# A change to a kernel

A Trainium2 kernel in raw Bass. Each change is traced through the code before it is run; then its result is given, and at the end why.

## The inputs

From the reference program:

~~~python
D_MODEL = 1024
BATCH = 1
SEQ = 512
DEPTH = 2
DEC_BATCH = 8
DEC_SEQ = 4
PAST_LEN = 2048
PAGE_SIZE = 128
HEAD_DIM = 64
EPS = 1e-6
ROPE_THETA = 10000.0
NEG_INF = -1e30
BIG = 1e9
FOX_HEADS = 8
FOX_WIDTH = FOX_HEADS * HEAD_DIM
FOX_QBLOCK = 128
FOX_GATE_BIAS = 4.0
POOL_WINDOWS = (2, 4, 8, 16)
POOL_GROUPS = len(POOL_WINDOWS)
POOL_WIDTH = D_MODEL - FOX_WIDTH
POOL_GROUP_CH = POOL_WIDTH // POOL_GROUPS
POOL_BUF = max(POOL_WINDOWS) - 1
AB_IN = 3 * FOX_WIDTH + FOX_HEADS + POOL_WIDTH
NSA_HEADS = D_MODEL // HEAD_DIM
NSA_KV_HEADS = 4
NSA_KV_WIDTH = NSA_KV_HEADS * HEAD_DIM
NSA_BRANCHES = 3
NSA_IN = NSA_HEADS * HEAD_DIM + 6 * NSA_KV_WIDTH + NSA_BRANCHES * NSA_HEADS
CMP_BLOCK = 32
CMP_STRIDE = 16
CMP_HIDDEN = 256
SEL_BLOCK = 64
SEL_TOPK = 16
WINDOW = 512
NSA_QBLOCK = 32
D_FF = ((8 * D_MODEL + 3 * 256 - 1) // (3 * 256)) * 256
N_AB = (DEPTH + 1) // 2
N_NSA = DEPTH // 2
kernel_name = 'fox_pool_nsa_adaln_decoder_step'
~~~

The reference program's inputs, by name, type and shape:

~~~text
x_prompt: float32 [1, 512, 1024]
x_sample: float32 [8, 4, 1024]
cache_fox_k: float32 [1, 160, 128, 8, 64]
cache_fox_v: float32 [1, 160, 128, 8, 64]
cache_fox_logf: float32 [1, 160, 128, 8]
state_pool: float32 [1, 8, 15, 512]
cache_nsa_kc: float32 [1, 160, 128, 4, 64]
cache_nsa_vc: float32 [1, 160, 128, 4, 64]
cache_nsa_ks: float32 [1, 160, 128, 4, 64]
cache_nsa_vs: float32 [1, 160, 128, 4, 64]
state_nsa_kw: float32 [1, 8, 512, 4, 64]
state_nsa_vw: float32 [1, 8, 512, 4, 64]
page_table: int32 [8, 16]
c_prompt: float32 [1, 1024]
c_sample: float32 [8, 1024]
w_mod: float32 [2, 1024, 6144]
b_mod: float32 [2, 6144]
norm_mix: float32 [2, 1024]
norm_ffn: float32 [2, 1024]
w_up: float32 [2, 1024, 5632]
w_down: float32 [2, 2816, 1024]
ab_w_in: float32 [1, 1024, 2056]
ab_b_fgate: float32 [1, 8]
ab_q_norm: float32 [1, 64]
ab_k_norm: float32 [1, 64]
ab_pool_map: float32 [1, 4, 128, 128]
ab_pool_scale: float32 [1, 512]
ab_w_out: float32 [1, 1024, 1024]
nsa_w_in: float32 [1, 1024, 2608]
nsa_b_gate: float32 [1, 48]
nsa_q_norm: float32 [1, 64]
nsa_k_norm: float32 [1, 3, 64]
nsa_cmp_pos_k: float32 [1, 32, 64]
nsa_cmp_w1_k: float32 [1, 2048, 256]
nsa_cmp_w2_k: float32 [1, 256, 64]
nsa_cmp_pos_v: float32 [1, 32, 64]
nsa_cmp_w1_v: float32 [1, 2048, 256]
nsa_cmp_w2_v: float32 [1, 256, 64]
nsa_w_out: float32 [1, 1024, 1024]
~~~

## The kernel

This version passes the check below. Parts that the changes do not touch are left out, as marked.

~~~python
from contextlib import ExitStack, contextmanager
import numpy as np
import concourse.bass as bass
from concourse import mybir
F32 = mybir.dt.float32
I32 = mybir.dt.int32
U32 = mybir.dt.uint32
F32R = mybir.dt.float32r
ALU = mybir.AluOpType
ACT = mybir.ActivationFunctionType
AX = mybir.AxisListType
ds = bass.ds
P = 128
D = 1024
KD = D // P
TP = 512
NB = 8
TS = 4
NS = NB * TS
NT = TP + NS
HALF = NT // 2
PT_TILES = TP // P
PAST = 2048
PAGE = 128
HD = 64
EPS = 1e-6
NEG = -1e30
BIG = 1e9
TINY = 2.0 ** -126
FH = 8
DFF = 2816
KF = DFF // P
NSA_BR = 3
STRIDE = 16
CPP = PAGE // STRIDE
RUN = 16
NCMP = PAST // STRIDE - 1
NCMP_P = TP // STRIDE - 1
NSEL = PAST // 64 + 1
POOLW = (2, 4, 8, 16)
SCALE = HD ** -0.5
# ... lines 42 to 47 stand in the diff
class Chain:
    def __init__(self, engine, semaphore):
        self.engine, self.semaphore = engine, semaphore
    def __call__(self, instruction):
        instruction.then_inc(self.semaphore, 1)
        self.engine.wait_ge(self.semaphore, 1)
        self.engine.sem_clear(self.semaphore)
class Kernel:
# ... lines 56 to 66 left out
            def sb(name, shape, dt=F32):
                return held.enter_context(nc.sbuf_tensor(f"{name}_{number}", shape, dt))
            def sem(name):
                made.append(held.enter_context(nc.semaphore(f"{name}_{number}")))
                return made[-1]
# ... lines 72 to 77 left out
            def _(pool):
                if drain:
                    pool.dma_reset(range(min(s.num for s in semaphores), max(s.num for s in semaphores) + 1))
                for s in semaphores:
                    pool.sem_clear(s)
    def keep(self, name, shape, dt=F32):
        return self.top.enter_context(self.nc.sbuf_tensor(name, shape, dt))
    def setup(self):
        nc, i = self.nc, self.i
        self.ps = self.top.enter_context(nc.psum_tensor("ps", [P, 8, 512], F32))
        ps = self.ps
# ... lines 89 to 93 left out
        self.ident, self.bd, self.rot, self.after, self.dmask = (part(P) for _ in range(5))
        self.cos, self.sin = part(NT), part(NT)
        self.rcount = part(4 * RUN).rearrange("p (g n) -> p g n", g=4)
        self.ones = part(P)
        self.cmask = part(PT_TILES * NCMP_P).rearrange("p (i c) -> p i c", i=PT_TILES)
        self.cvalid = part(1)
        self.overlap = part(NSEL)
        self.sel8 = part(NS)
        self.pmod = part(1)
        self.VT = self.keep("VT", [P, P])
        self.CT = self.keep("CT", [P, 82])
        self.X = self.keep("X", [P, KD, NT])
        self.H = self.keep("H", [P, KD, NT])
# ... lines 107 to 113 stand in the diff
            XR = sb("XR", [P, 5, D])
            PG, PF = sb("PG", [P, NB], I32), sb("PF", [P, 3, NB])
            vec_in, x_in, c_in, pg_in = sem("vec_in"), sem("x_in"), sem("c_in"), sem("pg_in")
            silu, tr, xev, dc = sem("silu"), sem("tr"), sem("xev"), sem("dc")
            n_vec = 15
            with nc.Block() as block:
                @block.sync
                def _(sp):
                    sp.dma_start(self.pages[:, :], i["page_table"].rearrange("(o b) n -> o (b n)", o=1)).then_inc(vec_in, 16)
                    sp.dma_start(CN[:, :], i["const"][:, 0:CONST]).then_inc(c_in, 16)
# ... lines 124 to 131 left out
                    for n, gain in enumerate(gains):
                        sp.dma_start(R2[76 + n:77 + n, :].rearrange("o (e d) -> o e d", e=2),
                                     gain.unsqueeze(1).to_broadcast([1, 2, HD])).then_inc(vec_in, 16)
# ... lines 135 to 137 left out
                def _(pool):
                    pool.dma_start(PG[:, :], i["page_table_t"].unsqueeze(1).to_broadcast([P // CPP, CPP, NB])).then_inc(pg_in, 16)
                @block.scalar
                def _(act):
                    act.wait_ge(vec_in, 16 * n_vec)
                    nc.scalar.activation(R2[0:72, :], R2[0:72, :], ACT.Silu).then_inc(silu, 1)
                @block.tensor
                def _(pe):
# ... lines 146 to 158 left out
                    nc.tensor.transpose(ps[:, 0, P:P + 82], R2[:, :], self.ident[0:82, 0:82]).then_inc(tr, 1)
                @block.vector
                def _(dve):
                    link = Chain(dve, dc)
                    for k in range(KD):
                        dve.wait_ge(tr, k + 2)
                        nc.vector.tensor_copy(X[:, k, 0:TP], ps[:, 2 + k % 6, :]).then_inc(xev, 1)
# ... lines 166 to 178 left out
    def modulation(self):
        nc, i, ps = self.nc, self.i, self.ps
        SLOTS = 4
        KH = KD // 2
        rounds = 12 // SLOTS
        with self.stage() as (sb, sem):
            W = sb("Wmod", [P, SLOTS, KD, 512])
# ... lines 186 to 268 left out
    def adaln(self, l, which):
        nc, ps, X, H, mod = self.nc, self.ps, self.X, self.H, self.mod
        with self.stage() as (sb, sem):
            V, R, T = sb("V", [P, NT]), sb("R", [P, NT]), sb("T", [P, NT])
# ... lines 273 to 293 left out
                def _(pe):
                    for k in range(KD):
                        pe.wait_ge(sq, k + 1)
                        for n in range(2):
                            last = nc.tensor.matmul(ps[:, n, 0:HALF], self.ones, H[:, k, n * HALF:(n + 1) * HALF],
                                                    start=(k == 0), stop=(k == KD - 1))
                    last.then_inc(ms, 1)
# ... lines 301 to 324 left out
    def linear(self, name, w, K, blocks, x, out=None, residual=None):
        nc, ps = self.nc, self.ps
# ... lines 327 to 340 left out
            dc, x_high, x_cut = sem("dc"), sem("x_high"), sem("x_cut")
# ... lines 342 to 430 left out
        nc, ps, H = self.nc, self.ps, self.H
# ... lines 432 to 449 left out
                    def _(sp):
                        for u in range(2):
                            sp.sem_inc(free[u], 1)
                        with sp.Fori(0, KF) as c:
                            for u in range(2):
                                take(sp, free[u])
                                sp.dma_start(RAW[:, u, :, :], up[:, :, u, ds(c * P, P)]).then_inc(full[u], 16)
# ... lines 457 to 519 left out
        nc, ps, X = self.nc, self.ps, self.X
# ... lines 521 to 536 left out
                def _(dve):
                    for t in range(5):
                        w = P if t < 4 else NS
                        for half in range(2):
                            dve.wait_ge(tr, 2 * t + half + 1)
                            nc.vector.tensor_copy(Y[0:w, t, half * 512:(half + 1) * 512], ps[0:w, (2 * t + half) % 8, :]).then_inc(ev, 1)
                @block.sync
                def _(sp):
                    for t in range(4):
                        sp.wait_ge(ev, 2 * t + 2)
                        sp.dma_start(self.o["y_prompt"][0, t * P:(t + 1) * P, :], Y[:, t, :]).then_inc(st, 16)
                    sp.wait_ge(ev, 10)
                    sp.dma_start(self.o["y_sample"].rearrange("b t d -> (b t) d"), Y[0:NS, 4, :]).then_inc(st, 16)
                    sp.wait_ge(st, 80)
# ... lines 551 to 554 left out
class Mixers(Kernel):
    def head_norm(self, PT, pairs, rope):
        nc, ps = self.nc, self.ps
        with self.stage() as (sb, sem):
            SQ = sb("SQ", [P, 2, 2, NT])
            V, R, T = sb("V", [P, 2, 2, NT]), sb("R", [P, 2, 2, NT]), sb("T", [P, 2, NT])
# ... lines 561 to 627 left out
        nc, ps, o = self.nc, self.ps, self.o
# ... lines 629 to 647 left out
                def _(pe):
                    for u, (t, q) in enumerate(units):
                        w = P if t < 4 else NS
                        if u >= 8:
                            evacuated(pe, u - 7)
                        for k in range(4):
                            last = nc.tensor.transpose(ps[0:w, u % 8, k * P:(k + 1) * P], PT[:, first + 4 * q + k, t * P:t * P + w], self.ident)
                        last.then_inc(tr, 1)
                @block.scalar
                def _(act):
                    copy(act, 0)
                @block.vector
                def _(dve):
                    copy(dve, 1)
# ... lines 662 to 674 left out
        nc, ps, i, H = self.nc, self.ps, self.i, self.H
# ... lines 676 to 685 left out
                def _(sp):
                    sp.dma_start(WF[:, :, :], i["ab_w_in"][:, 2048:2056].rearrange("(k p) n -> p k n", p=P)).then_inc(w_in, 16)
                    sp.dma_start(FB[:, :], i["ab_b_fgate"].rearrange("o (h x) -> (o h) x", x=1)).then_inc(w_in, 16)
                    sp.wait_ge(ev, 1)
                    sp.dma_start(self.o["fox_logf_p"][0, 0].rearrange("(t p) h -> p t h", p=P), LT[:, 0:4, :]).then_inc(st, 16)
                    sp.dma_start(self.o["fox_logf_s"][0].rearrange("b t h -> (b t) h"), LT[0:NS, 4, :]).then_inc(st, 16)
                    sp.wait_ge(st, 32)
                @block.gpsimd
                def _(pool):
                    for b in range(NB):
                        pool.indirect_dma_start(out=G[:, b, :], out_offset=None, in_=i["cache_fox_logf"],
                                                in_offset=bass.IndirectOffsetOnAxis(ap=self.ids[:, 0, b:b + 1], axis=0)).then_inc(past[b], 16)
# ... lines 698 to 713 left out
                def _(act):
                    link = Chain(act, act_c)
                    act.wait_ge(ea, 1)
                    link(nc.scalar.activation(L[:, :], XF[:, :], ACT.Abs))
                    link(nc.scalar.activation(L[:, :], L[:, :], ACT.Exp, scale=-1.0))
                    link(nc.scalar.activation(L[:, :], L[:, :], ACT.Ln, bias=1.0))
                    act.sem_inc(ea, 1)
# ... lines 721 to 755 left out
        nc, ps, i, o, H = self.nc, self.ps, self.i, self.o, self.H
# ... lines 757 to 821 left out
class Attention(Mixers):
    def prompt_chunks(self, sems, bufs, groups, prepare, outs):
        nc, ps = self.nc, self.ps
        P3, PTB, NM, RS, Q = bufs["P3"], bufs["PTB"], bufs["NM"], bufs["RS"], bufs["Q"]
        units = [(g, i) for g in range(len(groups)) for i in range(PT_TILES)]
        N = len(units)
        SB = (0, 1, 2, 6, 7)
        DEPTH = len(SB)
        NORM, TURN, COPY, PV, OUT = 2, 3, 4, 5, 8
# ... lines 831 to 835 left out
        with nc.Block() as block:
# ... lines 837 to 849 left out
                            last = nc.tensor.matmul(ps[:, SB[n % DEPTH], 0:w], self.ones[0:FH, :], G["bias"][:, 0:w], start=False, stop=True)
                        last.then_inc(sems["scores"], 1)
# ... lines 852 to 854 left out
                        pe.wait_ge(sems["probs"], m + 1)
                        if m >= 2:
                            pe.wait_ge(sems["turned_out"], m - 1)
# ... lines 858 to 862 left out
                        last.then_inc(sems["turned"], 1)
# ... lines 864 to 869 left out
                            pe.wait_ge(sems["turned_out"], 4 * (g + 1))
# ... lines 871 to 879 left out
                            last.then_inc(sems["pv"], 1)
            @block.scalar
            def _(act):
                prepare["act"](act)
                per_chunk = len(groups) // len(outs)
                for n in range(N + COPY):
                    if n > OUT and (n - OUT) % (4 * per_chunk) == 0:
                        chunk = (n - OUT) // (4 * per_chunk) - 1
                        act.wait_ge(sems["pv"], per_chunk * (chunk + 1))
                        nc.scalar.copy(outs[chunk], ps[:, 5, :]).then_inc(sems["out"], 1)
                    if n < N:
# ... lines 891 to 894 left out
                            act.wait_ge(sems["turned"], n - DEPTH + 1)
                        nc.scalar.activation(P3[:, n % DEPTH, 0:w], ps[:, SB[n % DEPTH], 0:w], ACT.Exp, bias=NM[:, n:n + 1],
                                             accum_out=RS[:, n:n + 1]).then_inc(sems["exp"], 1)
                    if COPY <= n < N + COPY:
                        m = n - COPY
                        g, i = units[m]
                        act.wait_ge(sems["turned"], m + 1)
                        if i == 0 and g >= 2:
                            act.wait_ge(sems["pv"], g - 1)
                        if dense(g):
                            src = ps[:, 3 + m % 2, 0:(i + 1) * P].rearrange("p (j q) -> p j q", q=P)
                            nc.scalar.copy(PTB[:, g % 2, 0:i + 1, i * P:(i + 1) * P], src).then_inc(sems["turned_out"], 1)
                        else:
                            w = width(g, i)
                            nc.scalar.copy(PTB[0:w, g % 2, 0, i * P:(i + 1) * P], ps[0:w, 3 + m % 2, 0:P]).then_inc(sems["turned_out"], 1)
                act.wait_ge(sems["pv"], len(groups))
                nc.scalar.copy(outs[-1], ps[:, 5, :])
            @block.vector
            def _(dve):
                link = Chain(dve, sems["dc"])
                prepare["dve"](dve)
                for n in range(N + NORM):
                    if n >= NORM:
                        m = n - NORM
                        dve.wait_ge(sems["exp"], m + 1)
                        nc.vector.reciprocal(RS[:, m:m + 1], RS[:, m:m + 1]).then_inc(sems["shares"], 1)
# ... lines 921 to 923 left out
                    w, scores = width(g, i), ps[:, SB[n % DEPTH], :]
                    dve.wait_ge(sems["scores"], n + 1)
# ... lines 926 to 929 left out
                    nc.vector.tensor_reduce(NM[:, n:n + 1], scores[:, 0:w], AX.X, ALU.max, negate=True).then_inc(sems["max"], 1)
            @block.gpsimd
            def _(pool):
                for n, (g, i) in enumerate(units):
# ... lines 934 to 939 left out
                    last.then_inc(sems["probs"], 1)
    PROMPT_SEMS = ("prep_act", "prep_dve", "scores", "max", "exp", "shares", "probs", "turned", "turned_out", "pv", "out", "dc")
    def fox_prompt(self, PT, TOK, NC):
        nc, H = self.nc, self.H
        with self.stage() as (sb, sem):
            sems = {n: sem("fp_" + n) for n in self.PROMPT_SEMS}
            bufs = dict(P3=sb("P3", [P, 5, TP]), PTB=sb("PTB", [P, 2, PT_TILES, TP]), NM=sb("NM", [P, 16]), RS=sb("RS", [P, 16]),
                        Q=sb("Qc", [P, 2, TP]))
            K, V, B = sb("Kc", [P, 2, TP]), sb("Vc", [P, PT_TILES, 2 * P]), sb("Bc", [FH, 4, TP])
            with nc.Fori(0, 2) as c:
                def on_dve(dve):
                    if dve is not None:
                        nc.vector.tensor_copy(bufs["Q"][:, :, :], PT[:, ds(2 * c, 2), 0:TP]).then_inc(sems["prep_dve"], 1)
# ... lines 953 to 956 left out
                def on_act(act):
                    if act is not None:
                        nc.scalar.copy(K[:, :, :], PT[:, ds(4 + 2 * c, 2), 0:TP]).then_inc(sems["prep_act"], 1)
                        nc.scalar.copy(V[:, :, :], TOK[:, 0:4, ds(512 + 2 * P * c, 2 * P)]).then_inc(sems["prep_act"], 1)
                    return 2
                groups = [dict(chunk=u, e=e, keys=K[:, u, :], n_keys=TP, value=lambda j, u=u, e=e: V[:, j, u * P + e * HD:u * P + (e + 1) * HD],
                               bias=B[:, 2 * u + e, :], gate=None, first=True, last=True) for u in range(2) for e in range(2)]
                self.prompt_chunks(sems, bufs, groups, {"dve": on_dve, "act": on_act},
                                   [H[:, ds(2 * c + u, 1), 0:TP].rearrange("p a n -> p (a n)") for u in range(2)])
                self.clear(list(sems.values()), drain=False)
    def gather(self, pool, table, col, where, dst, loaded):
        self.nc.gpsimd.indirect_dma_start(out=dst, out_offset=None, in_=where,
                                          in_offset=bass.IndirectOffsetOnAxis(ap=table[:, col:col + 1], axis=0)).then_inc(loaded, 16)
# ... lines 970 to 1130 stand in the diff
            NC, EP = sb("NC", [FH, NT]), sb("EP", [P, NB, PAGE])
            QN, VN = sb("QN", [P, 8, NS]), sb("VN", [NS, 512])
            with self.stage() as (sb2, _):
                PT = sb2("PT", [P, 16, NT])
                self.forget(NC, EP)
                self.linear("in", self.i["ab_w_in"], KD, 8, self.H, out=PT)
                TOK = sb2("TOK", [P, 5, 1024])
# ... lines 1138 to 1140 left out
                self.fox_prompt(PT, TOK, NC)
                with nc.Block() as block:
                    @block.vector
                    def _(dve):
                        nc.vector.tensor_copy(QN[:, :, :], PT[:, 0:8, TP:NT])
                        nc.vector.tensor_copy(VN[:, :], TOK[0:NS, 4, 512:1024])
            self.fox_decode(QN, VN, NC, EP)
        self.linear("out", self.i["ab_w_out"][0], KD, 4, self.H, residual=(0, 16))
class Trunk(Attention):
    def branch_gates(self, GT, GB):
        nc, ps, i, H = self.nc, self.ps, self.i, self.H
        M = NSA_BR * 16
        with self.stage() as (sb, sem):
            WG, BG = sb("WG", [P, KD, M]), sb("BG", [M, 1])
            G, DGt = sb("G", [M, NT]), sb("DGt", [M, M, NS])
            w_in, pre, ex, g, tr, mm, dc = (sem("bg_" + n) for n in ("w_in", "pre", "ex", "g", "tr", "mm", "dc"))
# ... lines 1157 to 1159 left out
                def _(sp):
                    sp.dma_start(WG[:, :, :], i["nsa_w_in"][:, 2560:2560 + M].rearrange("(k p) n -> p k n", p=P)).then_inc(w_in, 16)
                    sp.dma_start(BG[:, :], i["nsa_b_gate"].rearrange("o (h x) -> (o h) x", x=1)).then_inc(w_in, 16)
# ... lines 1163 to 1180 left out
                def _(act):
                    act.wait_ge(nb, 1)
                    act.wait_ge(pre, 1)
                    nc.scalar.activation(G[:, :].rearrange("p (h n) -> p h n", h=2), ps[0:M, 0:2, 0:HALF], ACT.Exp, bias=BG[:, 0:1],
                                         scale=-1.0).then_inc(ex, 1)
# ... lines 1186 to 1209 left out
            def _(sp):
                for v, n in enumerate("kv"):
                    sp.dma_start(PR[:, v, :], i["nsa_cmp_pos_" + n][0].rearrange("(k t) d -> k (t d)", t=2)).then_inc(w_in, 16)
                    sp.dma_start(W2[:, v, :, :], i["nsa_cmp_w2_" + n][0].rearrange("(m p) d -> p m d", p=P)).then_inc(w_in, 16)
                    sp.dma_start(W1[:, v, :, :], i["nsa_cmp_w1_" + n][0].rearrange("(k p) n -> p k n", p=P)).then_inc(w_in, 16)
                for n in ("nsa_kw", "nsa_vw"):
                    sp.dma_start(o[n + "_s"][0, :, 0:keep].rearrange("b t h d -> b (t h d)"),
                                 i["state_" + n][0, :, TS:512].rearrange("b t h d -> b (t h d)")).then_inc(copied, 16)
    def prepare_compression(self, W1, W2, PB, PR, w_in, copied):
        nc, ps = self.nc, self.ps
        with self.stage() as (sb, sem):
            PC, ROW = sb("PC", [P, 2, 16]), sb("ROW", [1, 2 * 256])
# ... lines 1222 to 1224 left out
                def _(sp):
                    sp.wait_ge(copied, 32)
# ... lines 1227 to 1304 left out
        nc, ps = self.nc, self.ps
# ... lines 1306 to 1320 left out
        nc, ps, n = self.nc, self.ps, TP // STRIDE
# ... lines 1322 to 1327 left out
                def _(sp):
                    for v, name in enumerate(("nsa_kc_p", "nsa_vc_p")):
                        heads = self.o[name][0, 0].rearrange("(c t) g d -> g c t d", t=STRIDE)
                        for g in range(4):
                            sp.dma_start(CH[v][:, g * 1024:(g + 1) * 1024].rearrange("c (t d) -> c t d", t=STRIDE), heads[g]).then_inc(ld[v], 16)
                @block.tensor
                def _(pe):
                    for v in range(2):
                        pe.wait_ge(ld[v], 64)
                        self.cmp_turn(pe, s, c, v, CH[v], n)
                        self.cmp_hidden(pe, s, c, v, n)
                    for v in range(2):
                        self.cmp_out(pe, s, c, v, n)
                @block.scalar
                def _(act):
                    for v in range(2):
                        self.cmp_turned_out(act, s, c, v, n, True)
                    for v in range(2):
                        self.cmp_gelu_act(act, s, c, v, n)
# ... lines 1347 to 1357 left out
    def nsa_prompt(self, PT, TOK, GT, KCP, VCP):
        nc, H = self.nc, self.H
        with self.stage() as (sb, sem):
            sems = {n: sem("np_" + n) for n in self.PROMPT_SEMS}
            bufs = dict(P3=sb("P3", [P, 5, TP]), PTB=sb("PTB", [P, 2, PT_TILES, TP]), NM=sb("NM", [P, 48]), RS=sb("RS", [P, 48]),
                        Q=sb("Qc", [P, 2, TP]))
            K = [sb("Ksel", [P, TP]), sb("Kwin", [P, TP]), sb("Kcmp", [P, NCMP_P])]
            V = [sb("Vsel", [P, PT_TILES, P]), sb("Vwin", [P, PT_TILES, P]), sb("Vcmp", [NCMP_P, 1, P])]
            GS = sb("GS", [P, PT_TILES, 2, 2, NSA_BR])
            with nc.Fori(0, 2) as gp:
                with nc.Block() as block:
                    @block.vector
                    def _(dve):
                        for n in range(2):
                            nc.vector.tensor_copy(K[n][:, :], PT[:, ds(12 + 4 * n + gp, 1), 0:TP].rearrange("p a n -> p (a n)"))
                        nc.vector.tensor_copy(K[2][:, :], KCP[:, ds(gp, 1), :].rearrange("p a n -> p (a n)"))
                    @block.scalar
                    def _(act):
                        for n in range(2):
                            nc.scalar.copy(V[n][:, :, :], TOK[:, 0:4, ds(768 + 512 * n + gp * P, P)])
                        nc.scalar.copy(V[2][:, 0, :], VCP[:, ds(gp * P, P)])
                with nc.Fori(0, 2) as rp:
# ... lines 1380 to 1400 left out
                    self.clear(list(sems.values()), drain=False)
    def nsa_decode(self, W1, W2, PB, QS, KN, VN, GB):
        nc, ps, i, H = self.nc, self.ps, self.i, self.H
        R = 16 * TS
        PAGES = PAST // PAGE
        CHUNKS = PAST // STRIDE
        WT = 512 // P
        vs_rows = i["cache_nsa_vs"][0].rearrange("n (c t) h d -> (n c) (t h d)", t=RUN)
        vw_rows = i["state_nsa_vw"][0].rearrange("b (p t) h d -> b p (t h d)", t=WT)
        with self.stage() as (sb, sem):
# ... lines 1411 to 1415 left out
            QB = sb("QB", [P, 2, R])
            SC, SS, SW = sb("SC", [R, NCMP]), sb("SS", [R, PAST + NS]), sb("SW", [R, 512 + NS])
            NM, RS, GR = sb("NM", [R, NSA_BR]), sb("RS", [R, NSA_BR]), sb("GR", [R, NSA_BR * NB])
            SCT, PI = sb("SCT", [NCMP, R]), sb("PI", [NCMP, 16])
            score, best, left = sb("score", [16, NSEL]), sb("best", [16, 16]), sb("left", [16, 2, NSEL])
# ... lines 1421 to 1423 left out
            O = sb("O", [R, 256])
            IX = sb("IX", [P, 1], U32)
            MASK, WM, SPREAD = sb("MASK", [R, NB, NS]), sb("WM", [R, TS]), sb("SPREAD", [16, R])
            const_in = sem("nd_const")
            c_full, c_free = ([sem(f"nd_{n}{v}") for v in range(2)] for n in ("c_full", "c_free"))
            ks_full, ks_free, kw_full, kw_free, v_free = (sem("nd_" + n) for n in ("ks_full", "ks_free", "kw_full", "kw_free", "v_free"))
            vs_loaded, vw_loaded = sem("nd_vs_loaded"), sem("nd_vw_loaded")
            h_free, h_done = ([sem(f"nd_{n}{m}") for m in range(2)] for n in ("h_free", "h_done"))
            summed, squared, scaled, tanh = (sem("nd_" + n) for n in ("summed", "squared", "scaled", "tanh"))
            hid_ready, kout, kc_ready, vout, vc_ready, queries = (sem("nd_" + n) for n in
                                                                  ("hid_ready", "kout", "kc_ready", "vout", "vc_ready", "queries"))
# ... lines 1435 to 1437 left out
            w_max, w_probs, w_turned, w_out = (sem("nd_" + n) for n in ("w_max", "w_probs", "w_turned", "w_out"))
            s_max, s_probs, s_turned, s_out = (sem("nd_" + n) for n in ("s_max", "s_probs", "s_turned", "s_out"))
            pv, o_ready, o_turned, heads_out, dc, ac, index_ready = (sem("nd_" + n) for n in (
                "pv", "o_ready", "o_turned", "heads_out", "dc", "ac", "index_ready"))
            with nc.Block(no_gpsimd_drain=True) as block:
                @block.sync
                def _(sp):
# ... lines 1445 to 1451 stand in the diff
                        for n in range(PAGES):
                            page = sp.value_load(self.pages[0:1, ds(b * PAGES + n, 1)], min_val=0, max_val=self.n_pages - 1)
                            sp.dma_start(dst[:, n, :], i[cache][ds(page, 1), :, :].rearrange("a p f -> p (a f)")).then_inc(full, 16)
                    with sp.Fori(0, NB) as b:
                        for v, cache in enumerate(("cache_nsa_kc", "cache_nsa_vc")):
                            take(sp, c_free[v])
# ... lines 1458 to 1461 left out
                        sp.dma_start(KW[:, :], i["kw_features"][ds(b, 1), :, :].rearrange("a p f -> p (a f)")).then_inc(kw_full, 16)
                @block.gpsimd
                def _(pool):
                    pool.sem_inc(v_free, 1)
                    with pool.Fori(0, NB) as b:
                        take(pool, v_free)
                        nc.gpsimd.tensor_copy(IX[:, :], self.ids[:, 0, ds(b, 1)]).then_inc(index_ready, 1)
                        take(pool, index_ready)
                        self.gather(pool, IX, 0, vs_rows, VS[:, :], vs_loaded)
                        pool.dma_start(VW[:, :], vw_rows[ds(b, 1), :, :].rearrange("a p f -> p (a f)")).then_inc(vw_loaded, 16)
                @block.tensor
                def _(pe):
# ... lines 1474 to 1483 left out
                    def scores(turn):
# ... lines 1485 to 1587 left out
                    def exponentials(tile, n, ready, then):
                        take(act, ready)
                        nc.scalar.activation(tile, tile, ACT.Exp, bias=NM[:, n:n + 1], accum_out=RS[:, n:n + 1]).then_inc(then, 1)
# ... lines 1591 to 1745 left out
    def nsa_layer(self):
        nc, i, o = self.nc, self.i, self.o
        with self.stage() as (sb, _):
            QS, KN, VN = sb("QS", [P, 8, NS]), sb("KN", [P, 4, NS]), sb("VN", [NS, 512])
            GB = sb("GB", [P, 16, NSA_BR, NS])
            c = dict(W1=sb("W1", [P, 2, 16, 256]), W2=sb("W2", [P, 2, 2, HD]), PB=sb("PB", [P, 2, 2]))
            with self.stage() as (sb2, sem2):
                PT, GT = sb2("PT", [P, 20, NT]), sb2("GT", [P, PT_TILES, 48])
                KCP, VCP = sb2("KCP", [P, 2, NCMP_P]), sb2("VCP", [NCMP_P, 256])
                PR = sb2("PR", [16, 2, P])
# ... lines 1756 to 1766 left out
                    def _(dve):
                        nc.vector.tensor_copy(QS[:, :, :], PT[:, 0:8, TP:NT])
                        nc.vector.tensor_copy(KN[:, 0:2, :], PT[:, 12:14, TP:NT])
                        nc.vector.tensor_copy(KN[:, 2:4, :], PT[:, 16:18, TP:NT])
                        nc.vector.tensor_copy(VN[:, 0:256], TOK[0:NS, 4, 768:1024])
                        nc.vector.tensor_copy(VN[:, 256:512], TOK[0:NS, 4, 1280:1536])
# ... lines 1773 to 1792 left out
def constants():
# ... lines 1794 to 1802 left out
    half = HD // 2
# ... lines 1804 to 1809 left out
    cvalid = (p >= 31).astype(np.float32)[:, None]
    row = np.arange(P)
    c, j = np.arange(P)[:, None] * STRIDE, np.arange(NSEL)[None, :] * 64
    overlap = (c < j + 64) & (c + 31 >= j)
    sel8 = (p[:, None] == np.arange(NS)[None, :] // TS)
    r = np.arange(FH * TS)
    sel = (p[:, None, None] // FH == np.arange(PAST // PAGE)[None, :, None]) & (p[:, None, None] % FH == r[None, None, :] // TS)
    new = np.arange(NS)
    rowmask = np.where((new[None, None, :] // TS == np.arange(NB)[None, :, None]) & (new[None, None, :] % TS <= row[:, None, None] % TS), 0.0, NEG)
    wm = np.where(np.arange(TS)[None, :] > row[:, None] % TS, 0.0, NEG)
    spread = p[:, None] == (np.arange(64) // 16 * TS + np.arange(64) % TS)[None, :]
# ... lines 1821 to 1827 stand in the diff
    _OUTS += [(f"fox_k_{_g}", (1, _b, _t, 8, 64)), (f"fox_v_{_g}", (1, _b, _t, 8, 64)), (f"fox_logf_{_g}", (1, _b, _t, 8)),
              (f"pool_{_g}", (1, _b, 15, 512))]
    _OUTS += [(f"nsa_{_n}_{_g}", (1, _b, _t, 4, 64)) for _n in ("kc", "vc", "ks", "vs")]
    _OUTS += [(f"nsa_{_n}_{_g}", (1, _b, 512, 4, 64)) for _n in ("kw", "vw")]
def lay_out(a):
    for n in ("cache_nsa_kc", "cache_nsa_vc"):
        c = a[n][0].reshape(-1, CPP, STRIDE // 2, 2, 4, HD)
        a[n] = np.ascontiguousarray(c.transpose(0, 3, 5, 2, 4, 1).reshape(-1, P, 256))
    k = a["cache_nsa_ks"][0].reshape(-1, PAGE, 2, 2, HD)
    a["cache_nsa_ks"] = np.ascontiguousarray(k.transpose(0, 3, 4, 2, 1).reshape(-1, P, 256))
    k = a["state_nsa_kw"][0].reshape(NB, 512, 2, 2, HD)
# ... lines 1839 to 1845 stand in the diff
    w = a["nsa_w_in"][0]
    q = w[:, :D].reshape(D, 2, 2, 4, HD).transpose(0, 1, 3, 2, 4).reshape(D, D)
    a["nsa_w_in"] = np.concatenate([q, w[:, D:]], axis=1)
    a["nsa_w_out"] = np.ascontiguousarray(a["nsa_w_out"][0].reshape(2, 2, 4, HD, D).transpose(0, 2, 1, 3, 4).reshape(D, D))
def build(nc, arrays):
    ins = {n: nc.dram_tensor("in_" + n, list(a.shape), mybir.dt.from_np(a.dtype), kind="ExternalInput").ap() for n, a in arrays.items()}
# ... lines 1852 to 1863 left out
~~~

## The check

Each version is built for the chip and then run in the instruction-level simulator with its race detector on. The run must end, and the outputs must be finite and agree with the reference within bounds. A version can fail by a data race, a semaphore race, a deadlock, NaN or inf, wrong values, a read of memory that it has not written, or a refusal by the build. The simulator fills memory that was never written with NaN and refuses most reads of bytes that still belong to an earlier tile.

## Change 1, to the kernel above

~~~diff
--- before.py
+++ after.py
@@ -42,6 +42,7 @@
 GELU_C = 0.7978845608028654
 SLOT = 4096
 CONST = 6 * P + 2 * NT + 4 * RUN + PT_TILES * NCMP_P + 1 + NSEL + NS + 1
+SAME_AT = CONST + PAST // PAGE * FH * TS + NB * NS + TS + 16 * TS
 def take(engine, semaphore, value=1):
     engine.wait_ge(semaphore, value)
     engine.sem_clear(semaphore)
@@ -107,7 +108,7 @@
         self.mod = self.keep("mod", [P, 2, 48, 9])
         self.ids = self.keep("ids", [P, 3, NB], U32)
         self.pages = self.keep("pages", [1, NB * PAST // PAGE], I32)
-        self.n_pages = i["cache_fox_k"].shape[0]
+        self.n_pages = i["cache_fox_kv"].shape[0]
         X, VT, CT, CN = self.X, self.VT, self.CT, self.CN
         with self.stage() as (sb, sem):
             R1, R2 = sb("R1", [P, P]), sb("R2", [82, P])
@@ -970,161 +971,148 @@
     def fox_decode(self, QN, VN, NC, EP):
         nc, ps, i, H = self.nc, self.ps, self.i, self.H
         R = FH * TS
-        half = RUN // 2
         PAGES = PAST // PAGE
-        v_rows = i["cache_fox_v"][0].rearrange("n (c t) h d -> (n c) (t h d)", t=half)
+        QUARTERS = 4
+        PER = PAGES // QUARTERS
+        S_BANK, NEW, TURN, TURN_NEW, OUT, HEADS, STATS = (0, 1), 2, 3, 4, 5, 6, 7
         with self.stage() as (sb, sem):
-            K = sb("K", [P, 2, PAGES, 512])
-            V = [[sb(f"V{s}{h}", [P, SLOT]) for h in range(2)] for s in range(2)]
-            QBA, QB = sb("QBA", [P, NB, 4 * R]), sb("QB", [P, 2, 4 * R])
-            PR = sb("PR", [R, PAST + NS])
-            SN, NM, RS, RR = sb("SN", [R, NS]), sb("NM", [R, 3]), sb("RS", [R, 2, 2]), sb("RR", [R, 2])
-            PTT, PTN = sb("PTT", [P, RUN * R]), sb("PTN", [NS, R])
-            O = sb("O", [R, 512])
-            IX = sb("IX", [P, 4], U32)
-            SEL, MASK = sb("SEL", [P, PAGES, R]), sb("MASK", [R, NB, NS])
+            KV = sb("KV", [P, 2, PAGES, 1024])
+            QBA = sb("QBA", [P, NB, 4 * R])
+            PR, PN = sb("PR", [P, 512]), sb("PN", [R, NS])
+            SN, NM, RS = sb("SN", [R, NS]), sb("NM", [P, 3]), sb("RS", [P, 2])
+            PTT, PTN = sb("PTT", [P, 512]), sb("PTN", [NS, R])
+            LEAST, ROW, W = sb("LEAST", [1, R]), sb("ROW", [1, P]), sb("W", [P, 3])
+            O = sb("O", [P, 512])
+            SEL, MASK, SAME = sb("SEL", [P, PAGES, R]), sb("MASK", [R, NB, NS]), sb("SAME", [P, P])
             const_in = sem("fd_const")
-            k_full, k_free = ([sem(f"fd_{n}{s}") for s in range(2)] for n in ("k_full", "k_free"))
-            v_loaded = [[sem(f"fd_v_loaded{s}{h}") for h in range(2)] for s in range(2)]
-            v_free = [sem(f"fd_v_free{s}") for s in range(2)]
+            kv_full = [sem(f"fd_kv_full{s}") for s in range(2)]
+            kv_free = [sem(f"fd_kv_free{s}") for s in range(2)]
             queries, scores, maxima, probs = (sem("fd_" + n) for n in ("queries", "scores", "maxima", "probs"))
-            turned, turned_out, pv, o_out, o_turned = (sem("fd_" + n) for n in ("turned", "turned_out", "pv", "o_out", "o_turned"))
-            heads_out, dc, index_ready = sem("fd_heads_out"), sem("fd_dc"), sem("fd_index")
+            turned, turned_out, pv, o_out, o_turned, heads_out = (sem("fd_" + n) for n in (
+                "turned", "turned_out", "pv", "o_out", "o_turned", "heads_out"))
+            m_turned, row_ready, row_exp, spread, weighed, summed, dc = (sem("fd_" + n) for n in (
+                "m_turned", "row_ready", "row_exp", "spread", "weighed", "summed", "dc"))
             with nc.Block(no_gpsimd_drain=True) as block:
                 @block.sync
                 def _(sp):
-                    sp.dma_start(SEL[:, :, :].rearrange("p n r -> p (n r)"), i["const"][:, CONST:CONST + PAGES * R]).then_inc(const_in, 16)
-                    sp.dma_start(MASK[:, :, :].rearrange("p b n -> p (b n)"), i["const"][0:R, CONST + PAGES * R:CONST + PAGES * R + NB * NS]).then_inc(const_in, 16)
-                    for s in range(2):
-                        sp.sem_inc(k_free[s], 1)
+                    at = CONST + PAGES * R
+                    sp.dma_start(SEL[:, :, :].rearrange("p n r -> p (n r)"), i["const"][:, CONST:at]).then_inc(const_in, 16)
+                    sp.dma_start(MASK[:, :, :].rearrange("p b n -> p (b n)"), i["const"][0:R, at:at + NB * NS]).then_inc(const_in, 16)
+                    sp.dma_start(SAME[:, :], i["const"][:, SAME_AT:SAME_AT + P]).then_inc(const_in, 16)
                     with sp.Fori(0, NB // 2) as j:
                         for s in range(2):
-                            take(sp, k_free[s])
+                            take(sp, kv_free[s])
                             for n in range(PAGES):
                                 page = sp.value_load(self.pages[0:1, ds(2 * j * PAGES + s * PAGES + n, 1)], min_val=0, max_val=self.n_pages - 1)
-                                sp.dma_start(K[:, s, n, :], i["cache_fox_k"][ds(page, 1), :, :].rearrange("a p f -> p (a f)")).then_inc(k_full[s], 16)
-                @block.gpsimd
-                def _(pool):
-                    for s in range(2):
-                        pool.sem_inc(v_free[s], 1)
-                    with pool.Fori(0, NB // 2) as j:
-                        for s in range(2):
-                            take(pool, v_free[s])
-                            for h in range(2):
-                                col = 2 * s + h
-                                nc.gpsimd.tensor_copy(IX[:, col:col + 1], self.ids[:, 1 + h, ds(2 * j + s, 1)]).then_inc(index_ready, 1)
-                                take(pool, index_ready)
-                                self.gather(pool, IX, col, v_rows, V[s][h][:, :], v_loaded[s][h])
+                                sp.dma_start(KV[:, s, n, :], i["cache_fox_kv"][ds(page, 1), :, :].rearrange("a p f -> p (a f)")).then_inc(kv_full[s], 16)
                 @block.tensor
                 def _(pe):
-                    def score(b, s):
-                        take(pe, queries)
-                        take(pe, k_full[s], 16 * PAGES)
-                        nc.tensor.matmul(ps[0:R, 4, 0:NS], self.sel8[0:FH, :], NC[:, TP:NT], start=True, stop=False)
+                    pe.wait_ge(const_in, 48)
+                    pe.wait_ge(queries, 1)
+                    for b in range(NB):
+                        s = b % 2
+                        pe.wait_ge(kv_full[s], 16 * PAGES * (b // 2 + 1))
+                        if b >= 2:
+                            pe.wait_ge(probs, b - 1)
+                        nc.tensor.matmul(ps[0:R, NEW, 0:NS], self.sel8[0:FH, :], NC[:, TP:NT], start=True, stop=False)
                         for hp in range(4):
-                            nc.tensor.matmul(ps[0:R, 4, 0:NS], QB[:, s, hp * R:(hp + 1) * R], QN[:, 4 + hp, :], start=False, stop=(hp == 3))
+                            nc.tensor.matmul(ps[0:R, NEW, 0:NS], QBA[:, b, hp * R:(hp + 1) * R], QN[:, 4 + hp, :], start=False, stop=(hp == 3))
                         for hp in range(4):
-                            for bank in range(4):
-                                last = nc.tensor.matmul(ps[0:R, bank, :], QB[:, s, hp * R:(hp + 1) * R], K[:, s, 4 * bank:4 * bank + 4, hp * P:(hp + 1) * P],
-                                                        start=(hp == 0), stop=(hp == 3), skip_group_check=True)
-                            for n in range(PAGES if hp == 0 else 0):
-                                nc.tensor.matmul(ps[0:R, n // 4, (n % 4) * P:(n % 4 + 1) * P], SEL[:, n, :],
-                                                 EP[:, ds(b, 1), :].rearrange("p a t -> p (a t)"), start=False, stop=False, skip_group_check=True)
+                            for a in range(QUARTERS):
+                                last = nc.tensor.matmul(ps[a * R:(a + 1) * R, S_BANK[s], :], QBA[:, b, hp * R:(hp + 1) * R],
+                                                        KV[:, s, PER * a:PER * (a + 1), hp * P:(hp + 1) * P], start=(hp == 0), stop=(hp == 3),
+                                                        skip_group_check=True)
+                            for n in range(PER if hp == 0 else 0):
+                                for a in range(QUARTERS):
+                                    nc.tensor.matmul(ps[a * R:(a + 1) * R, S_BANK[s], n * P:(n + 1) * P], SEL[:, PER * a + n, :], EP[:, b, :],
+                                                     start=False, stop=False, skip_group_check=True)
                         last.then_inc(scores, 1)
-                    def turn():
-                        take(pe, probs)
-                        for t in range(RUN):
-                            tokens = PR[:, 0:PAST].rearrange("r (c t) -> r t c", t=RUN)[:, t, :]
-                            nc.tensor.transpose(ps[:, 5, t * R:(t + 1) * R], tokens, self.ident[0:R, 0:R])
-                        nc.tensor.transpose(ps[0:NS, 7, 0:R], PR[:, PAST:PAST + NS], self.ident[0:R, 0:R]).then_inc(turned, 1)
-                    def values(s, loads):
-                        take(pe, turned_out)
-                        take(pe, heads_out)
-                        for h in range(2):
-                            pe.wait_ge(v_loaded[s][h], loads)
-                            for t in range(half * h, half * (h + 1)):
-                                nc.tensor.matmul(ps[0:R, 6, :], PTT[:, t * R:(t + 1) * R], V[s][h][:, (t % half) * 512:(t % half + 1) * 512],
-                                                 start=(t == 0), stop=False)
-                        nc.tensor.matmul(ps[0:R, 6, :], PTN[:, :], VN[:, :], start=False, stop=True).then_inc(pv, 1)
-                        take(pe, o_out)
+                        pe.wait_ge(maxima, b + 1)
+                        nc.tensor.transpose(ps[0:1, STATS, 0:P], NM[:, 2:3], self.ident).then_inc(m_turned, 1)
+                        pe.wait_ge(probs, b + 1)
+                        for n in range(PER):
+                            nc.tensor.transpose(ps[:, TURN, n * P:(n + 1) * P], PR[:, n * P:(n + 1) * P], self.ident)
+                        nc.tensor.transpose(ps[0:NS, TURN_NEW, 0:R], PN[:, :], self.ident[0:R, 0:R]).then_inc(turned, 1)
+                        pe.wait_ge(row_exp, b + 1)
+                        nc.tensor.matmul(ps[:, STATS, 128:129], ROW[:, :], self.ones[0:1, 0:1], start=True, stop=True).then_inc(spread, 1)
+                        pe.wait_ge(turned_out, b + 1)
+                        for n in range(PER):
+                            for a in range(QUARTERS):
+                                nc.tensor.matmul(ps[a * R:(a + 1) * R, OUT, :], PTT[:, n * P + a * R:n * P + (a + 1) * R],
+                                                 KV[:, s, PER * a + n, 512:1024], start=(n == 0), stop=(n == PER - 1 and a > 0), skip_group_check=True)
+                        nc.tensor.matmul(ps[0:R, OUT, :], PTN[:, :], VN[:, :], start=False, stop=True, skip_group_check=True).then_inc(pv, 1)
+                        pe.wait_ge(weighed, b + 1)
+                        nc.tensor.matmul(ps[:, STATS, 129:130], SAME[:, :], W[:, 1:2], start=True, stop=True).then_inc(summed, 1)
+                        pe.wait_ge(o_out, b + 1)
+                        if b:
+                            pe.wait_ge(heads_out, b)
                         for hp in range(4):
-                            last = nc.tensor.transpose(ps[:, 6, hp * R:(hp + 1) * R], O[:, hp * P:(hp + 1) * P], self.ident[0:R, 0:R])
+                            last = nc.tensor.matmul(ps[:, HEADS, hp * R:(hp + 1) * R], O[:, hp * P:(hp + 1) * P], SAME[:, 0:R], start=True, stop=True)
                         last.then_inc(o_turned, 1)
-                    pe.wait_ge(const_in, 32)
-                    score(0, 0)
-                    with pe.Fori(0, NB // 2 - 1) as j:
-                        for s in range(2):
-                            turn()
-                            score(2 * j + s + 1, 1 - s)
-                            values(s, j * 16 + 16)
-                    turn()
-                    score(NB - 1, 1)
-                    values(0, 16 * NB // 2)
-                    turn()
-                    values(1, 16 * NB // 2)
                 @block.scalar
                 def _(act):
-                    def exponentials(s):
-                        take(act, maxima)
-                        nc.scalar.activation(PR[:, 0:PAST].rearrange("r (a n) -> r a n", a=4), ps[0:R, 0:4, :], ACT.Exp, bias=NM[:, 2:3],
-                                             accum_out=RS[:, s, 0:1])
-                        nc.scalar.activation(PR[:, PAST:PAST + NS], SN[:, :], ACT.Exp, bias=NM[:, 2:3], accum_out=RS[:, s, 1:2]).then_inc(probs, 1)
-                    def turned_copy():
-                        take(act, turned)
-                        nc.scalar.copy(PTT[:, :], ps[:, 5, :])
-                        nc.scalar.copy(PTN[:, :], ps[0:NS, 7, 0:R]).then_inc(turned_out, 1)
-                    exponentials(0)
-                    with act.Fori(0, NB // 2 - 1) as j:
-                        for s in range(2):
-                            turned_copy()
-                            exponentials(1 - s)
-                    turned_copy()
-                    exponentials(1)
-                    turned_copy()
+                    for b in range(NB):
+                        act.wait_ge(maxima, b + 1)
+                        if b:
+                            act.wait_ge(turned, b)
+                        nc.scalar.activation(PR[:, :], ps[:, S_BANK[b % 2], :], ACT.Exp, bias=NM[:, 2:3], accum_out=RS[:, 0:1])
+                        nc.scalar.activation(PN[:, :], SN[:, :], ACT.Exp, bias=NM[0:R, 2:3], accum_out=RS[0:R, 1:2]).then_inc(probs, 1)
+                        act.wait_ge(row_ready, b + 1)
+                        nc.scalar.activation(ROW[:, :], ROW[:, :], ACT.Exp).then_inc(row_exp, 1)
+                        act.wait_ge(turned, b + 1)
+                        if b:
+                            act.wait_ge(pv, b)
+                        nc.scalar.copy(PTT[:, :], ps[:, TURN, :])
+                        nc.scalar.copy(PTN[:, :], ps[0:NS, TURN_NEW, 0:R]).then_inc(turned_out, 1)
                 @block.vector
                 def _(dve):
                     link = Chain(dve, dc)
-                    def place_queries(b, s):
-                        nc.vector.tensor_copy(QB[:, s, :], QBA[:, ds(b, 1), :].rearrange("p a n -> p (a n)")).then_inc(queries, 1)
-                    def maximum(b, s, more):
-                        take(dve, scores)
-                        dve.sem_inc(k_free[s], 1)
-                        link(nc.vector.tensor_tensor(SN[:, :], ps[0:R, 4, 0:NS], MASK[:, ds(b, 1), :].rearrange("p a n -> p (a n)"), ALU.add))
-                        nc.vector.tensor_reduce(NM[:, 0:1], ps[0:R, 0:4, :], AX.XY, ALU.max)
-                        link(nc.vector.tensor_reduce(NM[:, 1:2], SN[:, :], AX.X, ALU.max))
-                        link(nc.vector.tensor_reduce(NM[:, 2:3], NM[:, 0:2], AX.X, ALU.max, negate=True))
-                        dve.sem_inc(maxima, 1)
-                        if more:
-                            place_queries(b + 1, 1 - s)
-                    def output(b, s):
-                        take(dve, pv)
-                        dve.sem_inc(v_free[s], 1)
-                        link(nc.vector.tensor_tensor(RR[:, 0:1], RS[:, s, 0:1], RS[:, s, 1:2], ALU.add))
-                        link(nc.vector.reciprocal(RR[:, 1:2], RR[:, 0:1]))
-                        nc.vector.tensor_scalar(O[:, :], ps[0:R, 6, :], RR[:, 1:2], None, ALU.mult).then_inc(o_out, 1)
-                        take(dve, o_turned)
-                        heads = ps[:, 6, 0:4 * (R + 2 * TS)].rearrange("p (c x) -> p c x", c=4)
-                        for e in range(2):
-                            rr = slice(e * HD, (e + 1) * HD)
-                            last = nc.vector.tensor_copy(H[rr, 0:4, ds(TP + b * TS, TS)], heads[rr, :, e * TS:(e + 1) * TS])
-                        last.then_inc(heads_out, 1)
-                    dve.sem_inc(heads_out, 1)
-                    link(nc.vector.memset(QBA[:, :, :], 0.0))
+                    for s in range(2):
+                        dve.sem_inc(kv_free[s], 1)
+                    nc.vector.memset(QBA[:, :, :], 0.0)
+                    nc.vector.memset(RS[:, :], 0.0)
+                    link(nc.vector.memset(NM[:, :], NEG))
                     for hp in range(4):
                         for e in range(2):
                             rr, col = slice(e * HD, (e + 1) * HD), hp * R + (2 * hp + e) * TS
                             last = nc.vector.tensor_copy(QBA[rr, :, col:col + TS], QN[rr, hp, :].rearrange("p (b q) -> p b q", b=NB))
                     link(last)
-                    place_queries(0, 0)
-                    dve.wait_ge(const_in, 32)
-                    maximum(0, 0, True)
-                    with dve.Fori(0, NB // 2 - 1) as j:
-                        for s in range(2):
-                            maximum(2 * j + s + 1, 1 - s, True)
-                            output(2 * j + s, s)
-                    maximum(NB - 1, 1, False)
-                    output(NB - 2, 0)
-                    output(NB - 1, 1)
+                    dve.sem_inc(queries, 1)
+                    dve.wait_ge(const_in, 48)
+                    for b in range(NB):
+                        dve.wait_ge(scores, b + 1)
+                        if b:
+                            dve.wait_ge(row_exp, b)
+                        link(nc.vector.tensor_tensor(SN[:, :], ps[0:R, NEW, 0:NS], MASK[:, b, :], ALU.add))
+                        nc.vector.tensor_reduce(NM[0:R, 1:2], SN[:, :], AX.X, ALU.max)
+                        link(nc.vector.tensor_reduce(NM[:, 0:1], ps[:, S_BANK[b % 2], :], AX.X, ALU.max))
+                        link(nc.vector.tensor_reduce(NM[:, 2:3], NM[:, 0:2], AX.X, ALU.max, negate=True))
+                        dve.sem_inc(maxima, 1)
+                        dve.wait_ge(m_turned, b + 1)
+                        quarters = ps[0:1, STATS, 0:P].rearrange("p (a r) -> p a r", a=QUARTERS)
+                        link(nc.vector.tensor_reduce(LEAST[:, :], quarters.rearrange("p a r -> p r a"), AX.X, ALU.min))
+                        link(nc.vector.tensor_tensor(ROW[:, :].rearrange("p (a r) -> p a r", a=QUARTERS),
+                                                     LEAST[:, :].unsqueeze(1).to_broadcast([1, QUARTERS, R]), quarters, ALU.subtract))
+                        dve.sem_inc(row_ready, 1)
+                        dve.wait_ge(spread, b + 1)
+                        dve.wait_ge(probs, b + 1)
+                        nc.vector.tensor_copy(W[:, 2:3], ps[:, STATS, 128:129])
+                        link(nc.vector.tensor_tensor(W[:, 0:1], RS[:, 0:1], RS[:, 1:2], ALU.add))
+                        link(nc.vector.tensor_tensor(W[:, 1:2], W[:, 0:1], W[:, 2:3], ALU.mult))
+                        dve.sem_inc(weighed, 1)
+                        dve.wait_ge(summed, b + 1)
+                        link(nc.vector.reciprocal(W[:, 0:1], ps[:, STATS, 129:130]))
+                        link(nc.vector.tensor_tensor(W[:, 2:3], W[:, 2:3], W[:, 0:1], ALU.mult))
+                        dve.wait_ge(pv, b + 1)
+                        if b + 2 < NB:
+                            dve.sem_inc(kv_free[b % 2], 1)
+                        nc.vector.tensor_scalar(O[:, :], ps[:, OUT, :], W[:, 2:3], None, ALU.mult).then_inc(o_out, 1)
+                        dve.wait_ge(o_turned, b + 1)
+                        heads = ps[:, HEADS, 0:4 * (R + 2 * TS)].rearrange("p (c x) -> p c x", c=4)
+                        for e in range(2):
+                            rr = slice(e * HD, (e + 1) * HD)
+                            last = nc.vector.tensor_copy(H[rr, 0:4, TP + b * TS:TP + (b + 1) * TS], heads[rr, :, e * TS:(e + 1) * TS])
+                        last.then_inc(heads_out, 1)
     def fox_layer(self):
         nc = self.nc
         with self.stage() as (sb, _):
@@ -1445,7 +1433,7 @@
                     at = CONST + PAGES * FH * TS
                     sp.dma_start(MASK[:, :, :].rearrange("p b n -> p (b n)"), i["const"][0:R, at:at + NB * NS]).then_inc(const_in, 16)
                     sp.dma_start(WM[:, :], i["const"][0:R, at + NB * NS:at + NB * NS + TS]).then_inc(const_in, 16)
-                    sp.dma_start(SPREAD[:, :], i["const"][0:16, at + NB * NS + TS:]).then_inc(const_in, 16)
+                    sp.dma_start(SPREAD[:, :], i["const"][0:16, at + NB * NS + TS:SAME_AT]).then_inc(const_in, 16)
                     for s in c_free + [ks_free, kw_free]:
                         sp.sem_inc(s, 1)
                     def pages(b, cache, dst, full):
@@ -1821,7 +1809,7 @@
     parts = [np.eye(P), same_head, rot, (p[:, None] > p[None, :]) & (p[:, None] % FH == p[None, :] % FH), np.where(p[None, :] <= p[:, None], 0.0, NEG),
              np.cos(ang), np.sin(ang), np.broadcast_to(count.reshape(1, -1), (P, 4 * RUN)), np.ones((P, P)),
              cmask, cvalid, overlap, sel8, (p % CPP)[:, None],
-             sel, rowmask, wm, spread]
+             sel, rowmask, wm, spread, p[:, None] % (FH * TS) == p[None, :] % (FH * TS)]
     return np.concatenate([np.asarray(x, np.float32).reshape(P, -1) for x in parts], axis=1)
 _OUTS = [("y_prompt", (1, TP, D)), ("y_sample", (NB, TS, D))]
 for _g, _b, _t in (("p", 1, TP), ("s", NB, TS)):
@@ -1839,7 +1827,9 @@
     a["kw_features"] = np.ascontiguousarray(k.transpose(0, 3, 4, 2, 1).reshape(NB, P, 1024))
     a["page_table_t"] = np.ascontiguousarray(a["page_table"].T)
     k = a["cache_fox_k"][0]
-    a["cache_fox_k"] = np.ascontiguousarray(k.reshape(-1, PAGE, 4, 2, HD).transpose(0, 3, 4, 2, 1).reshape(-1, P, 512))
+    k = k.reshape(-1, PAGE, 4, 2, HD).transpose(0, 3, 4, 2, 1).reshape(-1, P, 512)
+    del a["cache_fox_k"]
+    a["cache_fox_kv"] = np.concatenate([k, a.pop("cache_fox_v")[0].reshape(-1, PAGE, 512)], axis=2)
     a["cache_fox_logf"] = np.ascontiguousarray(a["cache_fox_logf"][0].transpose(0, 2, 1).reshape(-1, PAGE))
     w = a["ab_w_in"][0]
     a["ab_w_in"] = np.concatenate([w[:, :1536], w[:, 1544:], w[:, 1536:1544]], axis=1)
~~~

### Trace

1. Hunks in order.
- `SAME_AT` is a new offset into `const`.
- `n_pages` is read from `cache_fox_kv`.
- `fox_decode` is rewritten. `KV [P,2,16,1024]` replaces `K` and `V`, and the gpsimd gather goes. New tiles: `PN`, `LEAST`, `ROW`, `W`, `SAME`. Banks: scores 0/1, `NEW` 2, `TURN` 3, `TURN_NEW` 4, `OUT` 5, `HEADS` 6, `STATS` 7. PE, ACT and DVE loops are unrolled over b with counting waits. SP keeps `Fori` and `take(sp, kv_free[s])`.
- The `SPREAD` load ends at `SAME_AT`.
- `constants` appends the 128x128 matrix `p % 32 == p' % 32`.
- `lay_out` joins K and V pages into 1024 columns.

2. Constants. R = 32. After `CONST`: `sel` 16·32 = 512, `rowmask` 8·32 = 256, `wm` 4, `spread` 64. `SAME_AT` = CONST + 512 + 256 + 4 + 64, which matches. `SPREAD` gets 64 columns, its `[16, 64]` shape. Three DMAs give `const_in` 48, and PE and DVE wait for 48.

3. Space. Old: `K` 64 KiB plus four `V` of 16 KiB, 128 KiB, plus `PR` 8320 B and `QB` 1 KiB. New: `KV` 2·16·1024·4 = 128 KiB, `PR` 2 KiB, `SAME` 512 B. The total falls.

4. `kv_free` and `kv_full`. DVE raises both `kv_free` once. SP takes each at j=0 and loads b=0, 1. Can an increment land beside a clear? The next increment, for b=0, follows `dve.wait_ge(pv, 1)`, which follows `kv_full[0]` ≥ 256, which follows DMAs issued after the clear. `b + 2 < NB` gives b=0..5, six more, for eight takes. PE waits 256·(b//2+1): 256, 256, 512, up to 1024 at b=6, 7. Loads for b+2 start only after `pv` ≥ b+1, so no later DMA can fill an earlier count. The last `KV` reader is the `OUT` group, and the Trainium skill, PSUM — Partial Sum Buffer, states that matmuls complete in program order, so `pv` covers it.

5. Score banks and `NEW`. Can scores of b overwrite what DVE or ACT still reads? PE reaches b only after `maxima` ≥ b and `probs` ≥ b in trip b−1. `maxima` follows linked reduces that come after the `NEW` read. Each quarter a writes partitions 32a..32a+31 with `start=(hp == 0)`; the same page says the clear covers only the quadrants written, so the four groups stay apart. `SEL[:, 4a+n, :]` lands on columns of page 4a+n, as `KV[:, s, 4a:4a+4, ...]` orders them.

6. `NM`, `RS`, `SN`. `NM` is filled with NEG and `RS` with 0 before the linked memset ends, so rows 32..127 of `NM[:,1]` and `RS[:,1]` are defined. At b ≥ 1 DVE rewrites `NM[:,2:3]` and `SN` after `row_exp` ≥ b, `probs` ≥ b and `m_turned` ≥ b, all waited in trip b−1 or at its head. ACT writes `RS` for b after `maxima` ≥ b+1, later than DVE's linked read of `RS`. `probs` rides on the second activation; ScalarE's queue is strict FIFO by that page.

7. `STATS`, bank 7, trip b. PE transpose into `[0:1, 0:128]` → `m_turned` → DVE reads, linked → `row_ready` → ACT exp → `row_exp` → PE writes column 128 → `spread` → DVE copies to `W[:,2:3]`. That copy has no link of its own; the next instruction, `link(tensor_tensor(W[:,0:1], RS...))`, does not read `W[:,2:3]`, and its wait comes before the multiply that does. Then `weighed` → PE writes column 129 → `summed` → linked reciprocal. The next transpose waits `maxima` ≥ b+2, raised after that reciprocal. PE and DVE alternate on the bank throughout. `ROW` is rewritten after `spread` ≥ b was waited.

8. `PR`, `PTT`, banks 3 and 4. ACT writes `PR` for b after `turned` ≥ b. PE rewrites `TURN` after `turned_out` ≥ b, waited in trip b−1. ACT rewrites `PTT` after `pv` ≥ b. All ordered.

9. `OUT`, `O`, `HEADS`. PE writes bank 5 for b after `o_out` ≥ b from trip b−1. `start=(n == 0)` opens each quadrant once. DVE writes `O` for b after `o_turned` ≥ b. PE writes bank 6 after `heads_out` ≥ b. The four `HEADS` matmuls are single groups on columns 0..127; a start clears bits, not data. `heads` views 160 columns as 4×40 and reads 40c+4e..+3, at most column 127, all written; this equals hp·32 + (2hp+e)·4.

10. Arithmetic. `NM[:,2]` = −m per (quarter, row), with new tokens in quarter 0. `LEAST` = min over a = −M. `ROW` = −M + m_a, so exp gives weights ≤ 1. `SAME` sums weight·sum over quarters; `W[:,2]` = weight/total. `O^T · SAME[:, 0:32]` adds the four quarters. `PTT[:, n·128 + 32a ...]` holds token partitions of page 4a+n, and `KV[..., 512:1024]` has tokens on partitions. The new-token part uses quarter 0's maximum and weight. `accum_out` into `RS` each trip: DVE never clears `RS`, and none is needed if the output is written from the engine's accumulator, which the ScalarE tables page describes as holding the sum; whether it restarts per instruction the Trainium skill does not say, and the old loop also reused `RS[:, s, 0:1]` uncleared.

11. Legality. The `ROW` subtract has one PSUM input. Transposes of `NM[:,2:3]` `[128,1]` and `PR` blocks `[128,128]` use the full `ident`. Score and `OUT` matmuls put outputs at partitions 0, 32, 64, 96 with 128-row operands from partition 0; the Trainium skill, TensorE: Matmul & The Clock Gate, lists these four starts for column tiles. It also notes an XBUS bug in quadrant 3, so start 96 is the open point. The spread matmul has K=1, N=1, and a different row tile from its neighbours, but those write other banks or are separated by waits. The `PTN` matmul has K=32 on row tile 0 and follows K=128 matmuls into bank 5, quadrant 0; the collision rule concerns different row tiles of one tiling mode, and these share row start 0.

12. Deadlock. Trip 0: scores → maxima → m_turned and probs → turned; `row_ready` needs only `m_turned`; ACT does `row_exp` before waiting `turned`; PE gives `spread`, `pv`, then waits `weighed`, which needs only `spread` and `probs`. `summed` → `o_out` → `o_turned` → `heads_out`. No cycle, and trip 7 differs only by the missing `kv_free` increment. Other users of `cache_fox_k` or `cache_fox_v` are not in the printed lines; the stage-end clearing is left out as well.

13. Weighing. No printed line gives a certain fault: counts balance, each reuse has a wait, and the merge is exact. The remaining risks are a builder refusal of the output at partition 96 or of the one-column matmuls, then a race report on the unlinked `W[:,2:3]` copy. The riskiest new access is bank 7 shared by PE and DVE, closed by `pe.wait_ge(row_exp, b + 1)`, `pe.wait_ge(weighed, b + 1)` and `pe.wait_ge(maxima, b + 1)`. The version is expected to pass.

Verdict before the run: it passes the check (chance of passing: 62 in 100).

### Result

The version passed the check.

## Why change 1 passed

A near version failed with a data race:

~~~text
PsumBankConflict: PSUM bank conflict (core 0): PE WRITE(ps) and the earlier DVE READ(ps) both use PSUM bank 7, partitions 0-31, and nothing orders them: the earlier instruction is DVE instruction #357 and engine PE is only synchronized with DVE instructions through #356.
Prior Instruction I-4164 : DVE TensorCopy out=[dt.float32@W_12_set+2:[[3, 128], [1, 1]]] in=[dt.float32@ps_set+3712:[[4096, 128], [1, 1]]]  update:S[fd_dc_12]++1
[cut]
~~~

From that version to this one:

~~~diff
--- before.py
+++ after.py
@@ -1097,8 +1097,8 @@
                         dve.wait_ge(spread, b + 1)
                         dve.wait_ge(probs, b + 1)
+                        nc.vector.tensor_copy(W[:, 2:3], ps[:, STATS, 128:129])
                         link(nc.vector.tensor_tensor(W[:, 0:1], RS[:, 0:1], RS[:, 1:2], ALU.add))
-                        link(nc.vector.tensor_tensor(W[:, 1:2], W[:, 0:1], ps[:, STATS, 128:129], ALU.mult))
+                        link(nc.vector.tensor_tensor(W[:, 1:2], W[:, 0:1], W[:, 2:3], ALU.mult))
                         dve.sem_inc(weighed, 1)
-                        link(nc.vector.tensor_copy(W[:, 2:3], ps[:, STATS, 128:129]))
                         dve.wait_ge(summed, b + 1)
                         link(nc.vector.reciprocal(W[:, 0:1], ps[:, STATS, 129:130]))
~~~

The weakest place is bank 7 (`STATS`), which PE writes three times and DVE reads between those writes in every trip. The deciding rule is in the Trainium skill, PSUM — Partial Sum Buffer: two engines on one bank × quadrant collide even at disjoint columns. The message applies the same rule.

In the near version `link(nc.vector.tensor_copy(W[:, 2:3], ps[:, STATS, 128:129]))` stood after `dve.sem_inc(weighed, 1)`. The message names that copy: I-4164 writes `W_12_set+2` from `ps_set+3712`, and 7·512 + 128 = 3712. PE was synchronized only through DVE #356, and the copy is #357. The printed part of the message does not name the PE write, but the code leaves one. The `spread` matmul is waited for before the copy, and the next transpose waits for a `maxima` raised after it. What remains is the `SAME` matmul into `ps[:, STATS, 129:130]`, which `pe.wait_ge(weighed, b + 1)` alone releases. The copy's own `link` held DVE, not PE.

Here the copy is issued before two linked instructions and before `dve.sem_inc(weighed, 1)`, and the multiply reads `W[:, 2:3]` from SBUF. Every DVE read of column 128 therefore precedes the increment PE waits on. The link on the add separates the unlinked copy from that multiply. The read of column 129 is linked before the next `maxima`, which the next transpose waits for. On the chip: not run.

The trace in hindsight. Step 7 decided it, following bank 7 through `spread`, the copy, `weighed` and `summed`; step 13 named the closing wait.

Step 12 is false in "trip 7 differs only by the missing `kv_free` increment". Against trip 0 it also waits `probs` ≥ 6, `heads_out` ≥ 7, `turned` ≥ 7, `pv` ≥ 7 and `row_exp` ≥ 7, all raised in earlier trips.

Step 10 is false in "DVE never clears `RS`": `nc.vector.memset(RS[:, :], 0.0)` clears it once before the loop, though not between trips. Step 11 is false in giving the spread matmul "a different row tile from its neighbours": `ROW` and `self.ones[0:1, 0:1]` start at partition 0, as the neighbours' operands do. Step 10 left `accum_out` to a guess. Step 12 left other cache users and the clearing to left-out lines.

For build and simulator, the run settles these, the output at partition 96, the one-column matmuls and the unlinked copy. The chip is not run.

To carry over. When a change packs small results into separate columns of one PSUM bank, check that every DVE read of that bank is covered by the increment that releases PE's next write there. A wait on the reader's own engine does not hold PE.
